# A change to a kernel

A Trainium2 kernel in raw Bass. Each change is traced through the code before it is run; then its result is given, and at the end why.

## The inputs

From the reference program:

~~~python
D_MODEL = 1024
BATCH = 1
SEQ = 512
DEPTH = 1
CHUNK = 64
Q_BLOCK = 128
EPS = 1e-6
GLA_HEADS = 4
GLA_DK = D_MODEL // 2 // GLA_HEADS
GLA_DV = D_MODEL // GLA_HEADS
GLA_GATE_RANK = 16
GLA_GATE_TEMP = 16.0
DSA_HEADS = 8
DSA_HEAD_DIM = 128
IDX_HEADS = 8
IDX_DIM = 64
TOPK_MAX = 256
N_GROUPS = 4
EXPERTS_PER_GROUP = 8
N_EXPERTS = N_GROUPS * EXPERTS_PER_GROUP
TOP_K_EXPERTS = 2
EXPERT_HIDDEN = D_MODEL // 2
GLA_QK_W = GLA_HEADS * GLA_DK
GLA_V_W = GLA_HEADS * GLA_DV
DSA_W = DSA_HEADS * DSA_HEAD_DIM
IN_SPLITS = (GLA_QK_W, GLA_QK_W, GLA_V_W, GLA_GATE_RANK, GLA_V_W,
             DSA_W, DSA_W, DSA_W, IDX_HEADS * IDX_DIM, IDX_DIM, IDX_HEADS,
             D_MODEL, D_MODEL)
IN_WIDTH = sum(IN_SPLITS)
kernel_name = "hybrid_gla_dsa_hiermoe_block"
_drawn_inputs = setup_inputs
def setup_inputs(seed: int = 0) -> dict:
    key = jax.random.key(seed)
    ks = jax.random.split(key, 24)
    f32 = jnp.float32
    L, D, F = DEPTH, D_MODEL, EXPERT_HIDDEN
    def nrm(k, shape, scale):
        return jax.random.normal(k, shape, f32) * scale
    return {
        "x": nrm(ks[0], (BATCH, SEQ, D), 1.0),
        "norm1_g": 1.0 + nrm(ks[1], (L, D), 0.05),
        "w_in": nrm(ks[2], (L, D, IN_WIDTH), D ** -0.5),
        "gla_w_a2": nrm(ks[3], (L, GLA_GATE_RANK, GLA_QK_W), GLA_GATE_RANK ** -0.5),
        "gla_b_a": nrm(ks[4], (L, GLA_QK_W), 0.02),
        "gla_norm_g": 1.0 + nrm(ks[5], (L, GLA_DV), 0.05),
        "dsa_q_norm_g": 1.0 + nrm(ks[6], (L, DSA_HEAD_DIM), 0.05),
        "dsa_k_norm_g": 1.0 + nrm(ks[7], (L, DSA_HEAD_DIM), 0.05),
        "idx_k_ln_g": 1.0 + nrm(ks[8], (L, IDX_DIM), 0.05),
        "idx_k_ln_b": nrm(ks[9], (L, IDX_DIM), 0.02),
        "w_branch_gla": nrm(ks[10], (L, GLA_V_W, D), GLA_V_W ** -0.5),
        "w_branch_dsa": nrm(ks[11], (L, DSA_W, D), DSA_W ** -0.5),
        "w_out": nrm(ks[12], (L, D, D), D ** -0.5),
        "norm2_g": 1.0 + nrm(ks[13], (L, D), 0.05),
        "w_router_group": nrm(ks[14], (L, D, N_GROUPS), D ** -0.5),
        "b_router_group": nrm(ks[15], (L, N_GROUPS), 0.01),
        "w_router_expert": nrm(ks[16], (L, D, N_EXPERTS), D ** -0.5),
        "b_router_expert": nrm(ks[17], (L, N_EXPERTS), 0.01),
        "w_exp_gate": nrm(ks[18], (L, N_EXPERTS, D, F), D ** -0.5),
        "w_exp_up": nrm(ks[19], (L, N_EXPERTS, D, F), D ** -0.5),
        "w_exp_down": nrm(ks[20], (L, N_EXPERTS, F, D), F ** -0.5),
    }
def setup_inputs(seed=0):
    import zlib
    import numpy as np
    out = dict(_drawn_inputs(seed))
    spreads = {}
    factors = {'gla_b_a': 5.175,
     'dsa_q_norm_g': 3.841,
     'dsa_k_norm_g': 3.947,
     'idx_k_ln_b': 3.817,
     'b_router_group': 31.508,
     'b_router_expert': 5.509}
    for name, (base, spread) in spreads.items():
        noise = np.random.default_rng([zlib.crc32(name.encode()), seed]).standard_normal(out[name].shape)
        drawn = base * np.exp(spread * noise) if base else spread * noise
        out[name] = __import__('jax').numpy.asarray(drawn.astype(out[name].dtype))
    for name, factor in factors.items():
        out[name] = (out[name] * factor).astype(out[name].dtype)
    return out
~~~

## The kernel

This version passes the check below. Parts that the changes do not touch are left out, as marked.

~~~python
from contextlib import ExitStack
import numpy as np
import concourse.bass as bass
from concourse import mybir
ALU = mybir.AluOpType
ACT = mybir.ActivationFunctionType
F32 = mybir.dt.float32
F32R = mybir.dt.float32r
BF16 = mybir.dt.bfloat16
I32 = mybir.dt.int32
U32 = mybir.dt.uint32
AX = mybir.AxisListType.X
# ... lines 13 to 22 left out
PIECE = 4096
class Steps:
# ... lines 25 to 30 left out
    def settle(self, n=None):
        self.eng.wait_ge(self.sem, self.base + (self.n if n is None else n))
def encoder_block(nc, x, norm1_g, w_in, gla_w_a2, gla_b_a, gla_norm_g, dsa_q_norm_g, dsa_k_norm_g,
# ... lines 34 to 45 left out
    NE = w_router_expert.shape[2]
# ... lines 47 to 50 left out
    T = S // P
    K = D // P
# ... lines 53 to 73 left out
    wgd = w_exp_gate[0].rearrange("e (p k) f -> e p k f", k=K)
    wud = w_exp_up[0].rearrange("e (p k) f -> e p k f", k=K)
    wgd_first, wud_first = [w[0, 0:2].rearrange("e (k p) f -> e p k f", k=K) for w in (w_exp_gate, w_exp_up)]
    wdd = w_exp_down[0].rearrange("e (h p c) d -> e p h c d", h=2, c=2)
    with ExitStack() as ctx:
# ... lines 79 to 122 left out
        AT, BT = [piece(i).rearrange("p (k t) -> p k t", k=K) for i in (9, 10)]
        AT_lo, BT_lo = [piece_r(i).rearrange("p (k t) -> p k t", k=K) for i in (9, 10)]
        AT_hi, BT_hi = [piece_r(i).rearrange("p (k t) -> p k t", k=K) for i in (3, 4)]
# ... lines 126 to 160 left out
        R = len(ring)
        w_place = [piece(i).rearrange("p (k f) -> p k f", k=K) for i in ring]
# ... lines 163 to 166 left out
        def both_of(e):
            i, j = ring[2 * e % R], ring[(2 * e + 1) % R]
            a, b = min(i, j), max(i, j)
            both = arena[:, a * PIECE:(b + 1) * PIECE].rearrange("p (q w) -> p q w", w=PIECE)[:, ::(b - a), :]
            return both.rearrange("p q (k f) -> p q k f", k=K), int(i > j)
# ... lines 172 to 189 left out
        before = sb("before", [P, P], BF16)
# ... lines 191 to 250 left out
        names = """setup_done g1_loaded wsm_loaded small_loaded ms_ready xn_ready xT_ready hT_hi_ready hT_lo_ready
            wsm_hi_ready wsm_lo_ready whi_ready wlo_ready AT_hi_ready AT_lo_ready BT_hi_ready BT_lo_ready
# ... lines 253 to 260 left out
            gu_part y_ready y_hi_ready y_lo_ready pick_ready comb_ps x_added
# ... lines 262 to 268 left out
        w_loaded = [sem(f"w_loaded{i}") for i in range(8)]
        wgu_loaded = [sem(f"wgu_loaded{i}") for i in range(R)]
# ... lines 271 to 274 left out
        N_IQ, N_GQ, N_GK, N_GV, N_GR, N_Q, N_DV, N_SA, N_END = [
            4 * b for b in (B_IQ, B_GQ, B_GK, B_GV, B_GR, B_Q, B_DV, B_SA, B_END)]
        Q_P = N_END
        Q_END = Q_P + 2 * K
        def pair_places(pair):
            b, second = divmod(pair, 2)
            if b in (B_GK, B_GV + 1, B_GR + 1):
                return 2 * 3 + second, 2 * 4 + second
            if b == B_DV:
                return 2 * 10 + 1 - second, 2 * 8 + 1 - second
            if pair == 2 * B_SA:
                return 2 * 5 + 1, 2 * 8
            return 2 * 1 + second, 2 * 2 + second
# ... lines 288 to 296 left out
        def loaded_at(q):
            if q < Q_P:
                return q % 8, q // 8 + 1
            return 4 + q % 4, Q_P // 8 + (q - Q_P) // 4 + 1
        loads_behind, user = [], {}
        for q in range(Q_END):
            place = (pair_places(q // 2)[0], q % 2)
            loads_behind.append(freed_by(user[place]) if place in user else 0)
            user[place] = q
        split_behind = list(loads_behind)
        split_behind[N_DV:N_DV + 4] = [N_DV - 2, N_DV - 2, N_DV - 1, N_DV - 1]
        split_behind[N_SA:N_SA + 2] = [N_DV + 4, N_DV + 4]
        LATER = tuple(range(1, T))
        ADMITTED = slice(P, S)
        def split_through(n):
            upto = n
            while upto < min(n + 4, Q_END - 1) and split_behind[upto + 1] <= n:
                upto += 1
            return upto
        SETUP_EPS, SETUP_WSM, SETUP_IDENT, SETUP_ALL, SETUP_TOKENS = 1, 2, 3, 4, 5
        KI_MEAN, KI_CEN, KI_SQ, KI_VAR = 1, 2, 3, 4
        TILES = 2 * T
        COMB_BANKS = (2, 3, 6)
        COPIED = {3: 0, TILES - 1: 4}
        ADDED = [j for j in range(TILES) if j not in COPIED]
        def last_added(j):
            return TILES * (PAIRS_E - 1) + ADDED.index(j) + 1
        LOTS_FROM = 24
# ... lines 325 to 330 stand in the diff
            p, q = divmod(e, 2)
            if p == 0:
# ... lines 333 to 339 stand in the diff
        assert NE % 3 == 2 and NE % 2 == 0
        UNITS = H * T
        SMALL_DMAS = 9
        def first_rows_T(k):
            return bank[2 + k % 6][:, k // 6 * P:(k // 6 + 1) * P]
        def index_units(n):
            u = 4 * (n - N_GQ - 1)
            return range(max(u, 0), min(max(u + 4, 0), (T - 1) * IH))
        GATE_PASSES = 3 * 2 * K
        early = [2] + [1] * UNITS + [0]
        late = [1] + [1 if u % 5 in (1, 3) else 0 for u in range(1, UNITS + 2)]
        first_pass = [0]
        for u in range(UNITS + 2):
            first_pass.append(min(first_pass[-1] + early[u] + late[u], GATE_PASSES))
        assert first_pass[-1] == GATE_PASSES
        def gate_tiles(u):
            return [p // 3 for p in range(first_pass[u], first_pass[u + 1]) if p % 3 == 2]
        block = ctx.enter_context(nc.Block())
        @block.sync
        def _(sp):
            def load_quarter(q, src):
                sp.dma_start(quarter(w_raw, q), src).then_inc(w_loaded[loaded_at(q)[0]], 16)
            for t in LATER:
                sp.dma_start(x_sb[:, t, :], xd[:, t, :]).then_inc(x_loaded[t], 16)
            sp.dma_start(x_sb[:, 0, :], xd[:, 0, :]).then_inc(x_loaded[0], 16)
            load_quarter(0, wind[:, :, O_IQ:O_IQ + P])
            with nc.allow_non_contiguous_dma(reason="a few narrow columns, once"):
                sp.dma_start(g1c[:, :], norm1_g[0].rearrange("(k p) -> p k", p=P)).then_inc(s["g1_loaded"], 16)
            load_quarter(1, wind[:, :, O_IQ + P:O_IQ + 2 * P])
# ... lines 369 to 373 left out
            for q in range(2, 4):
                load_quarter(q, wind[:, :, O_IQ + q * P:O_IQ + (q + 1) * P])
# ... lines 376 to 388 left out
            def load_next(q):
# ... lines 390 to 396 left out
                load_quarter(q, wind[:, :, at:at + P])
# ... lines 398 to 403 left out
            for f in range(2):
                for i, src in enumerate((pad_, pbd_)):
                    sp.wait_ge(s["acc_ready"], freed_by(Q_P + 2 * f + i - 4))
                    load_quarter(Q_P + 2 * f + i, src[:, :, f * P:(f + 1) * P])
            sp.wait_ge(s["acc_ready"], N_END)
            for hf in range(2):
                sp.dma_start(wout_sb[hf], woutd[:, :, hf * BLK:(hf + 1) * BLK]).then_inc(s["wout_loaded"], 16)
            with sp.Fori(0, K // 2 - 1) as g:
                for j in range(2):
                    sp.wait_ge(s["f_ready"], g * 2 + (j + 1))
                    for i, src in enumerate((pad_, pbd_)):
                        load_quarter(Q_P + 2 * j + i, src[:, :, bass.ds(g * (2 * P) + (j + 2) * P, P)])
            def load_down(e):
                sp.dma_start(wdn[e % 3], wdd[e]).then_inc(wdn_loaded[e % 3], 16)
            def load_down_half(e, h, c=slice(0, 2)):
                sp.dma_start(wdn_half(e, h)[:, c, :], wdd[e][:, h, c, :]).then_inc(wdn_loaded[e % 3], 16)
            for e in range(2):
                load_down_half(e, 0)
                load_down_half(e + 3, 1)
            sp.wait_ge(s["f_ready"], K)
            def expert(dram, e):
                return dram[bass.ds(e, 1)].rearrange("e p k f -> p (e k) f")
            def expert_down(e):
                return wdd[bass.ds(e, 1)].rearrange("e p h c d -> p (e h) c d")
            sp.dma_start(x2, xd).then_inc(s["x_again"], 16)
            CHUNKS = slice(0, K), slice(0, K // 2), slice(K // 2, K)
            def load(u, ks=CHUNKS[0]):
                if u // 2 < 2:
                    src = wud_first if u % 2 else wgd_first
# ... lines 433 to 441 stand in the diff
            sp.wait_ge(wout_lo_ready[0], K)
            sp.wait_ge(s["low_mix_used"], 1)
            load(2)
            sp.wait_ge(s["x_out_ready"], T)
            load(3)
            sp.wait_ge(s["low_mix_used"], 2)
            load(4)
            sp.wait_ge(s["x_out_ready"], T + 2)
            load_down_half(2, 0)
            sp.wait_ge(s["x_out_ready"], T + 3)
            load_down_half(2, 1, slice(0, 1))
            sp.wait_ge(s["x_out_ready"], 2 * T)
            load(5)
            load_down_half(2, 1, slice(1, 2))
            load(6)
            sp.wait_ge(s["lg_ps"], T)
            load_down_half(1, 1)
            sp.wait_ge(s["xg_T"], 1)
            sp.wait_ge(s["idx_ps"], 1)
            load_down_half(0, 1)
            for i in range(3):
                sp.wait_ge(s["gu_part"], i + 1)
                load(R, slice(2 * i, 2 * i + 2))
                load(R + 1, slice(2 * i, 2 * i + 2))
            sp.wait_ge(s["gu_ready"], 1)
            load(R, slice(6, K))
            load(R + 1, slice(6, K))
            sp.wait_ge(s["gu_part"], 4)
            load(R + 2, CHUNKS[1])
            load(R + 3, CHUNKS[1])
            sp.wait_ge(s["gu_ready"], 2)
            load(R + 2, CHUNKS[2])
            load(R + 3, CHUNKS[2])
            for e in range(4, NE - 1):
                if e > 4:
                    sp.wait_ge(s["gu_ready"], e - 2)
                    if e < LOTS_FROM:
                        load(2 * e + 1)
# ... lines 480 to 487 stand in the diff
                if e < NE - 2:
                    sp.wait_ge(s["y_ready"], e - 2)
                    if e == 4:
# ... lines 491 to 502 stand in the diff
                sp.wait_ge(s["y_ready"], NE)
                with sp.Fori(0, n_more) as t:
                    e = sp.value_load(own_i[0:1, bass.ds(t, 1)], min_val=0, max_val=NE - 1)
                    sp.wait_ge(s["y_ready"], t + NE)
                    sp.dma_start(w_place[0], expert(wgd, e)).then_inc(s["m_w"], 16)
                    sp.dma_start(w_place[1], expert(wud, e)).then_inc(s["m_w"], 16)
                    sp.dma_start(wdn[0], expert_down(e))\
                        .then_inc(s["m_w"], 16)
            for j in ADDED:
                hf, t = divmod(j, T)
                sp.wait_ge(s["x_added"], last_added(j))
                sp.dma_start(outd[:, t, hf * BLK:(hf + 1) * BLK], x2[:, t, hf * BLK:(hf + 1) * BLK])\
                    .then_inc(s["out_stored"], 16)
            sp.wait_ge(s["out_stored"], 16 * TILES)
        @block.tensor
        def _(pe):
            mm, tr = nc.tensor.matmul, nc.tensor.transpose
            def begin(n):
                if n >= 2:
                    pe.wait_ge(acc_free[n % 2], n // 2)
            def feature_pass(n, i):
                if i == 0:
                    begin(n)
                    pe.wait_ge(s["whi_ready"], n + 1)
                if i == 2:
                    pe.wait_ge(s["wlo_ready"], n + 1)
                w, h = quarter(w_lo if i == 2 else w_hi, n), hT_lo if i == 1 else hT_hi
                cols = ADMITTED if n < N_GQ else slice(0, S)
# ... lines 531 to 538 left out
            def token_tile(n):
# ... lines 540 to 543 left out
                for h, w in ((hT_hi, hi), (hT_lo, hi), (hT_hi, lo)):
                    if w is lo:
                        pe.wait_ge(s["wlo_ready"], 4 * b + 4)
                    for k in range(K):
                        last = mm(bank[n % 2][:, :], h[:, k, t * P:(t + 1) * P], w[:, :, k, :],
                                  start=(w is hi and h is hT_hi and k == 0), stop=(w is lo and k == K - 1))
# ... lines 550 to 558 left out
            def first_tile(w, h, k):
                return mm(bank[0][:, ADMITTED], quarter(w, 0)[:, k, :], h[:, k, ADMITTED],
                          start=(w is w_hi and h is hT_hi and k == 0), stop=(w is w_lo and k == K - 1))
# ... lines 562 to 583 left out
            for w, h in ((wsm_hi, hT_hi), (wsm_lo, hT_hi), (wsm_hi, hT_lo)):
                for k in range(K):
                    last = mm(bank[6][0:SMALL, :], w[:, k, :], h[:, k, :],
                              start=(w is wsm_hi and h is hT_hi and k == 0), stop=(h is hT_lo and k == K - 1))
# ... lines 588 to 603 left out
            def index_logits(u):
                i, h = u // IH + 1, u % IH
                n, half = (i + 1) * P, slice(h % 2 * ID, h % 2 * ID + ID)
# ... lines 607 to 651 left out
            def pair_kv(t, two):
# ... lines 653 to 659 left out
                for h in (2 * two, 2 * two + 1):
                    for c in range(2):
                        rows = slice(c * CHUNK, (c + 1) * CHUNK)
# ... lines 663 to 666 left out
            def pair_out(t):
# ... lines 668 to 670 left out
                for h in range(GH):
                    for c in range(2):
                        rows = slice(c * CHUNK, (c + 1) * CHUNK)
# ... lines 674 to 736 left out
            def branch_pass(f, i, part):
                src_hi, src_lo, which = ((AT_hi, AT_lo, "AT"), (BT_hi, BT_lo, "BT"))[i]
                q = Q_P + 2 * f + i
                place = Q_P + 2 * (f % 2) + i
# ... lines 741 to 814 left out
            PASSES = (HIGH, LOW_MIX, LOW_W), (LOW_MIX, LOW_W, HIGH)
            def out_pass(n, i, ks):
                hf, t = divmod(n, T)
                m, w = ((mix_hi, wout_hi[hf]), (mix_lo, wout_hi[hf]), (mix_hi, wout_lo[hf]))[i]
                first, last_one = i == PASSES[hf][0], i == PASSES[hf][-1]
                if n >= 4 and first:
# ... lines 821 to 823 left out
                for k in ks:
                    if t == 0 and first:
# ... lines 826 to 830 left out
                    last = mm(bank[4 + n % 4][:, :], m[:, k, t, :], w[:, k, :],
                              start=(first and k == 0), stop=(last_one and k == K - 1))
# ... lines 833 to 857 left out
            def first_rows(t, ks=range(K)):
# ... lines 859 to 862 left out
                if t == 0:
                    pe.wait_ge(s["x2_ready"], 2 * T if K - 1 in ks else T + 1)
                for k in ks:
# ... lines 866 to 873 left out
            router_logits(T - 1, 1)
            ranks(T - 2)
            first_rows(0, range(4, K))
            first_rows(1)
            first_rows(T - 2, range(4))
            ranks(T - 1)
            first_rows(T - 2, range(4, K))
            for j in range(T):
                last = mm(bank[3][:, 0:NE], ones_b[:, :], mask_b[:, j, :],
                          start=(j == 0), stop=(j == T - 1))
            last.then_inc(s["counts_ready"], 1)
            first_rows(T - 1)
            pe.wait_ge(s["placed"], T)
            for t in range(T):
                tokens_of_slots(t)
            def slot_scales():
                pe.wait_ge(s["rsg_ready"], 1)
                for t in range(T):
                    for k in range(TOP_E):
                        for half in range(2):
                            last = mm(bank[2][half * WIDE:(half + 1) * WIDE, 0:2 * NE], in_slot[:, t, k, :],
                                      rsg[:, k, t].rearrange("p v e -> p (v e)"),
                                      start=(t == 0 and k == 0), stop=(t == T - 1 and k == TOP_E - 1))
                last.then_inc(s["slot_sc_ps"], 1)
            def gather_transposes(b, done, ks=range(K)):
                for k in ks:
                    last = tr(bank[4 + k // 4 * 3][:, k % 4 * P:(k % 4 + 1) * P],
# ... lines 901 to 912 stand in the diff
                last.then_inc(done, 1)
            def hidden_transposes(done):
                for c in range(2):
                    last = tr(bank[5][:, c * P:(c + 1) * P], hid.rearrange("p (q c) -> p c q", c=2)[:, c, :], ident[:, :])
                last.then_inc(done, 1)
            def down(onto, halves, q, done):
                for k in range(F // P):
                    for hf in range(2):
                        half = (hf + q) % 2
                        last = mm(onto[half * WIDE:(half + 1) * WIDE, :], hidT[:, k % 2, k // 2, :],
                                  halves[k // 2][:, k % 2, hf * 512:(hf + 1) * 512], start=(k == 0), stop=(k == F // P - 1))
                last.then_inc(done, 1)
            def combine_tile(onto, picked, hi, lo, t, done):
                mm(onto, picked[:, t * P:(t + 1) * P], hi, start=True, stop=False)
                mm(onto, picked[:, t * P:(t + 1) * P], lo, start=False, stop=True).then_inc(done, 1)
            def combine(tiles):
                for c in tiles:
                    p, j = divmod(c, TILES)
                    hf, t = divmod(j, T)
                    if t == 0:
                        pe.wait_ge(s["pick_ready"], 2 * p + hf + 1)
                        pe.wait_ge(s["y_lo_ready"], 4 * p + 4 if hf else 4 * p + 3)
                    if c >= 3:
                        pe.wait_ge(s["x_added"], c - 2)
                    combine_tile(bank[COMB_BANKS[c % 3]][:, :], pick[hf], y_hi[p % 2][hf], y_lo[p % 2][hf], t, s["comb_ps"])
            def combine_last():
                p = PAIRS_E - 1
                pe.wait_ge(s["x_added"], TILES * p)
                for j, b in COPIED.items():
                    hf, t = divmod(j, T)
                    mm(bank[b][:, :], ident[:, :], x2[:, t, hf * BLK:(hf + 1) * BLK], start=True, stop=False)
                for j in range(TILES):
                    hf, t = divmod(j, T)
                    if t == 0:
                        pe.wait_ge(s["pick_ready"], 2 * p + hf + 1)
                        pe.wait_ge(s["y_lo_ready"], 4 * p + 4 if hf else 4 * p + 3)
                    b = COPIED[j] if j in COPIED else COMB_BANKS[ADDED.index(j) % 3]
                    if j not in COPIED and ADDED.index(j) >= 3:
                        pe.wait_ge(s["x_added"], last_added(ADDED[ADDED.index(j) - 3]))
                    cols = slice(t * P, (t + 1) * P)
                    mm(bank[b][:, :], pick[hf][:, cols], y_hi[p % 2][hf], start=j not in COPIED, stop=False)
                    mm(bank[b][:, :], pick[hf][:, cols], y_lo[p % 2][hf], start=False, stop=True)\
                        .then_inc(s["comb_ps"], 1)
            def product(e):
                gate, up = 2 * e, 2 * e + 1
                up_loaded = wgu_loaded[up % R], wgu_loads(up)
                pe.wait_ge(wgu_loaded[gate % R], wgu_loads(gate))
                if e < LOTS_FROM:
# ... lines 961 to 967 stand in the diff
                gather_transposes(p % 2, s["xg_T"], ks)
            def transposes_of(e):
                pe.wait_ge(s["hid_ready"], e + 1)
                hidden_transposes(s["hidT_ps"])
            def down_of(e):
                pe.wait_ge(s["hidT_ready"], e + 1)
                pe.wait_ge(wdn_loaded[e % 3], wdn_loads(e))
                if e >= 1 and y_bank(e) is bank[1]:
                    pe.wait_ge(s["y_lo_ready"], 2 * e)
                down(y_bank(e), [wdn_half(e, h) for h in range(2)], e % 2, s["y_ready"])
            product(0)
            slot_scales()
            product(1)
            for e in range(2):
                transposes_of(e)
                next_rows(1, range(e * K // 2, (e + 1) * K // 2))
# ... lines 984 to 996 stand in the diff
                combine(third)
            n_more = pe.value_load(own_i[0:1, MORE:MORE + 1], min_val=0, max_val=MORE)
            with pe.If(n_more > 0):
                pe.wait_ge(s["x_added"], TILES * (PAIRS_E - 1))
                pe.wait_ge(s["y_lo_ready"], 2 * NE)
                with pe.Fori(0, n_more) as t:
                    pe.wait_ge(s["m_xg"], t * 16 + 16)
                    gather_transposes(0, s["xg_T"])
                    pe.wait_ge(s["m_w"], t * 48 + 48)
                    pe.wait_ge(s["he_ready"], t + (NE + 1))
                    gate_up(bank[0], both_of(0)[0], 0, s["gu_ready"])
                    pe.wait_ge(s["hid_ready"], t + (NE + 1))
                    hidden_transposes(s["hidT_ps"])
                    pe.wait_ge(s["hidT_ready"], t + (NE + 1))
                    down(bank[1], [wdn[0][:, h] for h in range(2)], 0, s["y_ready"])
                    pe.wait_ge(s["y_lo_ready"], t * 2 + (2 * NE + 2))
                    pe.wait_ge(s["m_pick"], t * 2 + 2)
                    for j in range(TILES):
                        hf, i = divmod(j, T)
                        if j >= 3:
                            pe.wait_ge(s["m_added"], t * TILES + (j - 2))
                        combine_tile(bank[COMB_BANKS[j % 3]][:, :], m_pick[hf], y_hi[0][hf], y_lo[0][hf], i, s["m_comb"])
                    pe.wait_ge(s["m_added"], t * TILES + TILES)
            combine_last()
        @block.scalar
        def _(act):
# ... lines 1023 to 1035 left out
            done = [1]
            def split_hi(upto):
                while done[0] <= min(upto, Q_END - 1):
                    q = done[0]
                    act.wait_ge(w_loaded[loaded_at(q)[0]], 16 * loaded_at(q)[1])
# ... lines 1041 to 1043 left out
                    done[0] += 1
# ... lines 1045 to 1074 left out
            def evict_tokens(n, first, dst, func=ACT.Copy):
                half, t = divmod(n - first, T)
# ... lines 1077 to 1119 left out
            def evict_out(t, hf):
                act.wait_ge(s["oT_ready"], 2 * t + hf + 1)
                A(AT[:, 4 * hf:4 * hf + 4, t * P:(t + 1) * P],
# ... lines 1123 to 1149 left out
                evict_tokens(n, N_DV, dv)
                if n == N_DV:
                    root(2 * H - 1)
                if n in (N_DV + 1, N_DV + 2):
                    evict_out(T - 1, n - N_DV - 1)
            def gate_tile(n):
                before_tile(N_SA + n)
                act.wait_ge(s["acc_ready"], N_SA + n + 1)
                A(gates[n // K][:, n % K], by_token_tile(bank[n % 2][:, :]), ACT.Exp, scale=-1.0)\
                    .then_inc(acc_free[n % 2], 1)
            def hi_of(dst, src, k, done_):
                A(dst[:, k], src[:, k], ACT.Copy).then_inc(s[done_], 1)
            act.wait_ge(s["AT_ready"], 2 * T)
            for u in range(UNITS + 2):
                if u < UNITS:
                    n = (u % T + 1) * P
                    act.wait_ge(s["lmax_ready"], u + 1)
                    A(prob[u % 3][:, 0:n], prob[u % 3][:, 0:n], ACT.Exp, bias=nmx[:, u:u + 1],
                      scale=float(HD) ** -0.5, accum_out=psm[:, u:u + 1]).then_inc(s["prob_ready"], 1)
                if u >= 2:
                    v = u - 2
                    n = (v % T + 1) * P
                    act.wait_ge(s["pT_ready"], v + 1)
                    if v >= 3:
                        act.wait_ge(s["av_done"], v - 2)
                    A(probT[v % 3][:, 0:n], bank[4 + v % 2][:, 0:n], ACT.Copy).then_inc(s["pT_evicted"], 1)
                    if v % T == 0 and v >= T:
# ... lines 1177 to 1186 stand in the diff
            act.wait_ge(s["av_done"], UNITS)
            A(BT[:, H - 1, :], bank[6 + (H - 1) % 2][:, :], ACT.Copy).then_inc(s["BT_ready"], 1)
            act.wait_ge(s["BT_ready"], H)
            hi_of(BT_hi, BT, H - 1, "BT_hi_ready")
            split_hi(Q_P + 3)
            for f in range(K):
                split_hi(Q_P + 2 * f + 5)
                if f >= 1:
                    act.wait_ge(s["mix_ready"], f)
                    hi_of(mix_hi, mixT, f - 1, "mix_hi_ready")
            act.wait_ge(s["AT_used"], 1)
            for hf in range(2):
                act.wait_ge(s["wout_loaded"], 16 * (hf + 1))
                for k in range(K):
                    hi_of(wout_hi[hf], wout_sb[hf], k, "wout_hi_ready")
                if hf == 0:
                    act.wait_ge(s["f_ready"], K)
                    act.wait_ge(s["mix_ready"], K)
                    hi_of(mix_hi, mixT, K - 1, "mix_hi_ready")
            rows = x2_rows.rearrange("(t p) d -> p t d", p=P)
            def mean_square_of_x2(t, hf):
                act.wait_ge(s["x2_ready"], T * hf + t + 1)
                if t or hf:
                    act.wait_ge(s["h2_ms"], T * hf + t + hf)
                A(squares, x2[:, t, hf * BLK:(hf + 1) * BLK], ACT.Square, scale=float(D) ** -0.5,
                  accum_out=(ms if hf else ms_first)[:, t:t + 1]).then_inc(s["h2_ms"], 1)
            def root_of_x2(t):
# ... lines 1214 to 1216 left out
                act.wait_ge(s["x2T_ps"], T * hf + t + 1)
                A(x2T[:, 4 * hf:4 * hf + 4, t * P:(t + 1) * P],
                  bank[hf][:, :].rearrange("p (k t) -> p k t", k=4), ACT.Copy).then_inc(s["x2T_ready"], 1)
            for t in range(T):
                mean_square_of_x2(t, 0)
            act.wait_ge(s["h2_ms"], T)
            A(ms_first[:, :], ms_first[:, :], ACT.Identity, bias=eps[:, 0:1]).then_inc(s["h2_ms"], 1)
            act.dma_start(rows[:, :, 0:BLK], x2[:, :, 0:BLK]).then_inc(s["x2_stored"], 16)
            for t in range(T):
                evict_x2T(t, 0)
            for t in range(T):
                act.wait_ge(s["x2_ready"], T + t + 1)
                evict_x2T(t, 1)
                act.dma_start(rows[:, t, BLK:D], x2[:, t, BLK:D]).then_inc(s["x2_stored"], 16)
                mean_square_of_x2(t, 1)
                root_of_x2(t)
            act.wait_ge(s["exps_in"], 1)
            A(tg[:, :, :], tg[:, :, :], ACT.Exp).then_inc(s["exps_out"], 1)
            A(wt[:, 1, :], wt[:, 1, :], ACT.Exp).then_inc(s["exps_out"], 1)
            def high_parts(onto, b, q, done):
                for hf in range(2):
                    half = (hf + q) % 2
                    rows = slice(half * WIDE, (half + 1) * WIDE)
                    A(y_hi[b][hf][rows, :], onto[rows, :], ACT.Copy).then_inc(done, 1)
            act.wait_ge(s["slot_sc_ready"], 1)
            def silu(e):
                act.wait_ge(s["gu_ready"], e + 1)
# ... lines 1244 to 1255 stand in the diff
                    act.wait_ge(s["comb_ps"], TILES * (p - 1))
                high_parts(y_bank(e), p % 2, q, s["y_hi_ready"])
            n_more = act.value_load(own_i[0:1, MORE:MORE + 1], min_val=0, max_val=MORE)
            with act.If(n_more > 0):
                act.wait_ge(s["comb_ps"], TILES * (PAIRS_E - 1))
                with act.Fori(0, n_more) as t:
                    act.wait_ge(s["m_xg"], t * 16 + 16)
                    A(m_scratch[0:WIDE, :], xg[0][0:WIDE, :], ACT.Square, scale=float(D) ** -0.5,
                      accum_out=m_ms[0:WIDE, :]).then_inc(s["m_sq"], 1)
                    act.wait_ge(s["m_sq"], t + 1)
                    A(m_ms[0:WIDE, :], m_ms[0:WIDE, :], ACT.Sqrt, bias=eps[0:WIDE, 0:1]).then_inc(s["m_root"], 1)
                    act.wait_ge(s["gu_ready"], t + (NE + 1))
                    act.wait_ge(s["m_rs"], t * 3 + 3)
                    A(silu_g, gate_half(0), ACT.Silu, scale=m_sc[:, 0:1]).then_inc(s["silu_ready"], 1)
                    act.wait_ge(s["hidT_ps"], t + (NE + 1))
                    A(hidT, bank[5][:, 0:HALF].rearrange("p (c h s) -> p c h s", c=2, h=2), ACT.Copy)\
                        .then_inc(s["hidT_ready"], 1)
                    act.wait_ge(s["y_ready"], t + (NE + 1))
                    high_parts(bank[1], 0, 0, s["y_hi_ready"])
            for i, (j, b) in enumerate(COPIED.items()):
                hf, t = divmod(j, T)
                act.wait_ge(s["comb_ps"], TILES * (PAIRS_E - 1) + j + 1)
                A(x2[:, t, hf * BLK:(hf + 1) * BLK], bank[b][:, :], ACT.Copy).then_inc(s["act_s"], 1)
                act.wait_ge(s["act_s"], 2 * T + i + 1)
                act.dma_start(outd[:, t, hf * BLK:(hf + 1) * BLK], x2[:, t, hf * BLK:(hf + 1) * BLK])\
                    .then_inc(s["out_stored"], 16)
            act.wait_ge(s["out_stored"], 16 * TILES)
        @block.vector
        def _(dve):
# ... lines 1285 to 1305 left out
            for k in range(K):
                lo_of_rows(K, k, slice(0, P), first_rows_T(k))
# ... lines 1308 to 1558 left out
            def evict_gathered(q, done, g2=g2w):
# ... lines 1560 to 1564 left out
                last.then_inc(done, 1)
# ... lines 1566 to 1646 left out
            st.settle()
            st.did(V.tensor_scalar(tabf[:, :, :], tabf[:, :, :], float(ROWS), None, ALU.add))
            st.settle()
            V.tensor_copy(tab_more[:, :, :], tabf[:, :, :]).then_inc(s["own_ready"], 1)
            dve.wait_ge(s["slot_sc_ps"], 1)
            V.tensor_copy(slot_sc[:, :, :], bank[2][:, 0:2 * NE].rearrange("p (v e) -> p v e", v=2))\
                .then_inc(s["slot_sc_ready"], 1)
            dve.wait_ge(s["slot_sc_ready"], 1)
            dve.wait_ge(s["setup_done"], SETUP_TOKENS)
            def add_tile(j, picture):
                hf, t = divmod(j, T)
                return V.tensor_tensor(x2[:, t, hf * BLK:(hf + 1) * BLK], picture,
                                       x2[:, t, hf * BLK:(hf + 1) * BLK], ALU.add)
            def add_combined(tiles):
                for c in tiles:
                    dve.wait_ge(s["comb_ps"], c + 1)
                    if c >= TILES:
                        dve.wait_ge(s["x_added"], c - TILES + 1)
                    add_tile(c % TILES, bank[COMB_BANKS[c % 3]][:, :]).then_inc(s["x_added"], 1)
            def pick_tokens(p):
                for hf in range(2):
                    V.tensor_scalar(pick[hf], tok_iota, tok_pair[:, hf, p:p + 1], None, ALU.is_equal)\
                        .then_inc(s["pick_ready"], 1)
            def low_part(onto, b, q, hf, done):
                half = (hf + q) % 2
                rows = slice(half * WIDE, (half + 1) * WIDE)
                V.tensor_tensor(y_lo[b][hf][rows, :], onto[rows, :], y_hi[b][hf][rows, :].bitcast(F32), ALU.subtract)\
# ... lines 1674 to 1680 stand in the diff
            def low_parts(e):
                for hf in range(2):
                    dve.wait_ge(s["y_hi_ready"], 2 * e + hf + 1)
                    low_part(y_bank(e), e // 2 % 2, e % 2, hf, s["y_lo_ready"])
            gated(0)
            gated(1)
            low_parts(0)
            dve.wait_ge(s["xg_T"], 2)
            for q in range(2):
                evict_gathered(q, s["he_ready"])
            low_parts(1)
            pick_tokens(0)
            for e in range(2, NE - 2):
                p, q = divmod(e, 2)
                gated(e)
                if p + 1 < PAIRS_E:
                    dve.wait_ge(s["xg_T"], p + 2)
                    evict_gathered(q, s["he_ready"])
                first, second, third = combined_in(e)
                add_combined(first + second + third)
# ... lines 1701 to 1714 stand in the diff
            with dve.If(n_more > 0):
                dve.wait_ge(s["x_added"], TILES * (PAIRS_E - 1))
                with dve.Fori(0, n_more) as t:
                    dve.wait_ge(s["xg_T"], t + (PAIRS_E + 1))
                    evict_gathered(0, s["he_ready"])
                    V.tensor_copy(tok_more[0:WIDE, 0:1], row_more[0:WIDE, 0:1])
                    V.tensor_copy(tok_more[WIDE:P, 1:2], row_more[WIDE:P, 0:1]).then_inc(s["m_rs"], 1)
                    dve.wait_ge(s["m_root"], t + 1)
                    V.reciprocal(m_sc[0:WIDE, 0:1], m_ms[0:WIDE, :])
                    V.reciprocal(m_sc[WIDE:P, 0:1], m_ms[0:WIDE, :]).then_inc(s["m_rs"], 1)
                    dve.wait_ge(s["m_rs"], t * 3 + 2)
                    V.tensor_tensor(m_sc[:, 1:2], m_sc[:, 0:1], row_more[:, 1:2].bitcast(F32), ALU.mult)\
                        .then_inc(s["m_rs"], 1)
                    for hf in range(2):
                        V.tensor_scalar(m_pick[hf], tok_iota, tok_more[:, hf:hf + 1], None, ALU.is_equal)\
                            .then_inc(s["m_pick"], 1)
                    dve.wait_ge(s["m_rs"], t * 3 + 3)
                    dve.wait_ge(s["silu_ready"], t + (NE + 1))
                    V.scalar_tensor_tensor(hid, up_half(0), m_sc[:, 1:2], silu_g,
                                           ALU.mult, ALU.mult).then_inc(s["hid_ready"], 1)
                    for hf in range(2):
                        dve.wait_ge(s["y_hi_ready"], t * 2 + (2 * NE + hf + 1))
                        low_part(bank[1], 0, 0, hf, s["y_lo_ready"])
                    for j in range(TILES):
                        dve.wait_ge(s["m_comb"], t * TILES + (j + 1))
                        add_tile(j, bank[COMB_BANKS[j % 3]][:, :]).then_inc(s["m_added"], 1)
# ... lines 1741 to 1746 left out
        def _(pool):
# ... lines 1748 to 1778 left out
            def split_lo(first, end):
                for q in range(first, end):
# ... lines 1781 to 1783 left out
            pool.wait_ge(w_loaded[0], 16)
# ... lines 1785 to 1837 left out
            def head_lo(which, k):
                src, lo, hi = (AT, AT_lo, AT_hi) if which == "AT" else (BT, BT_lo, BT_hi)
# ... lines 1840 to 1843 left out
            for u in range(UNITS + 2):
# ... lines 1845 to 1847 left out
                if u >= T and u % T == 0:
                    head_lo("AT", u // T - 1)
# ... lines 1850 to 1852 left out
            split_lo(split, Q_P + 4)
            split_lo(Q_P + 4, Q_END)
# ... lines 1855 to 1860 left out
            def scatter(entries, k, t, end, done):
                pool.indirect_dma_start(
                    out=row_token, out_offset=bass.IndirectOffsetOnAxis(ap=entries[:, k, t:t + 1], axis=0),
                    in_=entry[:, k, t, :], in_offset=None, bounds_check=end - 1, oob_is_err=False)\
                    .then_inc(done, 16)
# ... lines 1866 to 1877 left out
            def gather(sl, tokens, done):
                pool.indirect_dma_start(
                    out=xg[sl], out_offset=None, in_=x2_rows,
                    in_offset=bass.IndirectOffsetOnAxis(ap=tokens, axis=0),
                    bounds_check=S - 1, oob_is_err=False).then_inc(done, 16)
# ... lines 1883 to 1927 left out
~~~

## The check

Each version is built for the chip and then run in the instruction-level simulator with its race detector on. The run must end, and the outputs must be finite and agree with the reference within bounds. A version can fail by a data race, a semaphore race, a deadlock, NaN or inf, wrong values, a read of memory that it has not written, or a refusal by the build. The simulator fills memory that was never written with NaN and refuses most reads of bytes that still belong to an earlier tile.

## Change 1, to the kernel above

~~~diff
--- before.py
+++ after.py
@@ -325,6 +325,12 @@
         LOTS = {R: 4, R + 1: 4, R + 2: 2, R + 3: 2, **{u: 2 for u in range(2 * LOTS_FROM, 2 * NE)}}
         def wgu_loads(u):
             return 16 * sum(LOTS.get(v, 1) for v in range(u % R, u + 1, R))
+        def second_quarter_loaded(e):
+            return w_loaded[e % 3]
+        def fourth_quarter_loaded(e):
+            return w_loaded[4 + e % 3]
+        def quarter_loads(e, projections):
+            return 16 * projections + 32 * ((e - LOTS_FROM) // 3 + 1)
         def wdn_loads(e):
             return 16 * (e // 3 + 3)
         def combined_in(e):
@@ -333,7 +339,7 @@
                 return [], [], []
             tiles = list(range(TILES * (p - 1), TILES * p))
             if p == PAIRS_E - 1:
-                return ([], tiles[6:], []) if q else (tiles[:3], tiles[3:4], tiles[4:6])
+                return (tiles[5:7], tiles[7:], []) if q else (tiles[:3], tiles[3:4], tiles[4:5])
             tiles = tiles[T * q:T * q + T]
             first = 2 if q else 0
             return tiles[:first], tiles[first:first + 1], tiles[first + 1:]
@@ -433,9 +439,15 @@
                 else:
                     src = wud if u % 2 else wgd
                 sp.dma_start(w_place[u % R][:, ks, :], src[u // 2][:, ks, :]).then_inc(wgu_loaded[u % R], 16)
-            def load_both(e, ks, u):
-                sp.dma_start(w_place[2 * e % R][:, ks, :], wgd[e][:, ks, :]).then_inc(wgu_loaded[u % R], 16)
-                sp.dma_start(w_place[(2 * e + 1) % R][:, ks, :], wud[e][:, ks, :]).then_inc(wgu_loaded[u % R], 16)
+            def load_quarter(e, i, landed):
+                ks = slice(2 * i, 2 * i + 2)
+                sp.dma_start(w_place[2 * e % R][:, ks, :], wgd[e][:, ks, :]).then_inc(landed, 16)
+                sp.dma_start(w_place[(2 * e + 1) % R][:, ks, :], wud[e][:, ks, :]).then_inc(landed, 16)
+            def load_quarters(e):
+                load_quarter(e, 0, wgu_loaded[2 * e % R])
+                load_quarter(e, 1, second_quarter_loaded(e))
+                load_quarter(e, 2, wgu_loaded[(2 * e + 1) % R])
+                load_quarter(e, 3, fourth_quarter_loaded(e))
             sp.wait_ge(s["mix_ready"], K)
             load(0)
             load(1)
@@ -480,8 +492,7 @@
                     if e + 1 < LOTS_FROM:
                         load(2 * e + 2)
                     if e >= LOTS_FROM:
-                        load_both(e, CHUNKS[1], 2 * e)
-                        load_both(e, CHUNKS[2], 2 * e + 1)
+                        load_quarters(e)
                 if e == 4:
                     sp.wait_ge(s["y_ready"], 1)
                     load_down_half(3, 0)
@@ -491,12 +502,12 @@
                         load_down_half(4, 0)
                     else:
                         load_down(e)
+            sp.wait_ge(s["y_ready"], NE - 4)
+            load_down(NE - 2)
             sp.wait_ge(s["gu_ready"], NE - 3)
-            load_both(NE - 1, CHUNKS[1], 2 * NE - 2)
-            load_both(NE - 1, CHUNKS[2], 2 * NE - 1)
-            for e in (NE - 2, NE - 1):
-                sp.wait_ge(s["y_ready"], e - 2)
-                load_down(e)
+            load_quarters(NE - 1)
+            sp.wait_ge(s["y_ready"], NE - 3)
+            load_down(NE - 1)
             sp.wait_ge(s["own_ready"], 1)
             n_more = sp.value_load(own_i[0:1, MORE:MORE + 1], min_val=0, max_val=MORE)
             with sp.If(n_more > 0):
@@ -901,12 +912,12 @@
                               xg[b].rearrange("p (q k) -> p k q", k=K)[:, k, :], ident[:, :])
                 if K - 1 in ks:
                     last.then_inc(done, 1)
-            def gate_up(onto, both, q, done, parts=(), second_lot=None):
+            def gate_up(onto, both, q, done, parts=(), quarters=None):
                 for k in range(K):
                     if k in parts:
                         last.then_inc(s["gu_part"], 1)
-                    if k == K // 2 and second_lot is not None:
-                        pe.wait_ge(*second_lot)
+                    if quarters is not None and k in (2, 4, 6):
+                        pe.wait_ge(*quarters[k // 2 - 1])
                     for hf in range(2):
                         last = mm(onto[hf * WIDE:(hf + 1) * WIDE, :], hTe[q][:, k, :],
                                   both[:, :, k, hf * HALF:(hf + 1) * HALF], start=(k == 0), stop=(k == K - 1))
@@ -961,7 +972,8 @@
                     pe.wait_ge(*up_loaded)
                 pe.wait_ge(s["he_ready"], e + 1)
                 gate_up(product_bank(e), both_of(e)[0], e % 2, s["gu_ready"], {0: (2, 4, 6), 1: (4,)}.get(e, ()),
-                        up_loaded if e >= LOTS_FROM else None)
+                        ((second_quarter_loaded(e), quarter_loads(e, (Q_P + 4) // 8)), up_loaded,
+                         (fourth_quarter_loaded(e), quarter_loads(e, Q_P // 8 + (Q_END - Q_P) // 4))) if e >= LOTS_FROM else None)
             def next_rows(p, ks=range(K)):
                 pe.wait_ge(s["he_ready"], 2 * p)
                 pe.wait_ge(xg_loaded[p % 2], 16 * ((p + 1) // 2))
@@ -984,13 +996,10 @@
                 down_of(e)
             for e in range(2, NE):
                 first, second, third = combined_in(e)
-                if e < NE - 1:
-                    product(e)
+                product(e)
                 if e % 2 == 0 and e < NE - 2:
                     next_rows(e // 2 + 1)
                 combine(first)
-                if e == NE - 2:
-                    product(NE - 1)
                 transposes_of(e)
                 combine(second)
                 down_of(e)
@@ -1177,10 +1186,10 @@
                         act.wait_ge(s["av_done"], v)
                         h = v // T - 1
                         A(BT[:, h, :], bank[6 + h % 2][:, :], ACT.Copy).then_inc(s["BT_ready"], 1)
+                if u >= T and u % T == 0:
+                    hi_of(AT_hi, AT, u // T - 1, "AT_hi_ready")
                 for n in gate_tiles(u):
                     gate_tile(n)
-                if u >= T and u % T == 0:
-                    hi_of(AT_hi, AT, u // T - 1, "AT_hi_ready")
                 if u > T and u % T == 2 and u // T - 1 < H - 1:
                     act.wait_ge(s["BT_ready"], u // T)
                     hi_of(BT_hi, BT, u // T - 1, "BT_hi_ready")
@@ -1244,12 +1253,12 @@
                 A(silu_g, gate_half(e), ACT.Silu, scale=slot_sc[:, 0, e:e + 1]).then_inc(s["silu_ready"], 1)
             for e in range(NE):
                 p, q = divmod(e, 2)
-                if e not in (1, NE - 1):
+                if e != 1:
                     silu(e)
                 act.wait_ge(s["hidT_ps"], e + 1)
                 A(hidT, bank[5][:, 0:HALF].rearrange("p (c h s) -> p c h s", c=2, h=2), ACT.Copy)\
                     .then_inc(s["hidT_ready"], 1)
-                if e in (0, NE - 2):
+                if e == 0:
                     silu(e + 1)
                 act.wait_ge(s["y_ready"], e + 1)
                 if p >= 2:
@@ -1674,7 +1683,7 @@
                     .then_inc(done, 1)
             def gated(e):
                 dve.wait_ge(s["silu_ready"], e + 1)
-                if e in (1, NE - 1):
+                if e == 1:
                     dve.wait_ge(s["hidT_ps"], e)
                 V.scalar_tensor_tensor(hid, up_half(e), slot_sc[:, 1, e:e + 1], silu_g,
                                        ALU.mult, ALU.mult).then_inc(s["hid_ready"], 1)
@@ -1701,14 +1710,12 @@
                 if q == 1:
                     pick_tokens(p)
                 low_parts(e)
-            first, second, third = combined_in(NE - 2)
-            gated(NE - 2)
-            add_combined(first)
-            gated(NE - 1)
-            add_combined(second + third)
-            low_parts(NE - 2)
-            first, second, third = combined_in(NE - 1)
-            add_combined(first + second + third)
+            for e in (NE - 2, NE - 1):
+                first, second, third = combined_in(e)
+                gated(e)
+                add_combined(first + second + third)
+                if e == NE - 2:
+                    low_parts(e)
             pick_tokens(PAIRS_E - 1)
             low_parts(NE - 1)
             n_more = dve.value_load(own_i[0:1, MORE:MORE + 1], min_val=0, max_val=MORE)
~~~

### Trace

1. Hunks in order.
 - Helpers `second_quarter_loaded` (`w_loaded[e % 3]`), `fourth_quarter_loaded` (`w_loaded[4 + e % 3]`) and `quarter_loads`.
 - `combined_in` re-splits the last eight tiles, 112 to 119.
 - SP: `load_both` becomes a new `load_quarter`/`load_quarters`, and the tail reorders `load_down(30)`, expert 31's weights and `load_down(31)`.
 - PE: `gate_up` waits at k = 2, 4, 6; `product` passes three pairs; `product(31)` moves after expert 30.
 - ACT: `hi_of(AT_hi, ...)` goes ahead of `gate_tiles(u)`; `silu(31)` returns to its own trip.
 - DVE: `gated` loses its `hidT_ps` wait for 31; the last two experts become a loop.

2. Does the second `load_quarter` in the same Python function capture earlier calls? The old two-argument form is called for projection quarters and through `load_next`, all printed before `def load(u...)`. `Fori` bodies are traced where they stand. The rebinding comes after the branch-weight loop, so no old call sees it.

3. Are the base counts right? `loaded_at(q)` gives `q % 8, q // 8 + 1` for q < `Q_P`, where `Q_P` is a multiple of 4. If `Q_P % 8` is 4, semaphores 0 to 3 received `Q_P//8 + 1` loads; if it is 0, `Q_P//8`. `(Q_P + 4)//8` matches both. Semaphores 4 to 7 received `Q_P//8` plus the branch quarters: four before the Fori and 3*4 inside, 16 = 2K, four each. `Q_P // 8 + (Q_END - Q_P) // 4` is `Q_P//8 + 4`, in agreement. The body of `load_next` is left out, but `loaded_at` fixes its count.

4. New increments: each quarter issues two DMAs, 32 in all. e=24 gives base+32 on `w_loaded[0]` and `[4]`; e=27 gives base+64; e=30 gives base+96. e=31 uses indices 1 and 5, after 25 and 28, also base+96. `32 * ((e - LOTS_FROM) // 3 + 1)` yields 32, 64, 96 and 96.

5. Can another expert's DMA satisfy one of these waits? The Trainium skill's DMA page warns that two DMAs in flight on one semaphore can fill each other's count. Expert e+3 is issued only after `gu_ready >= e+1`, when `product(e)` has passed all its waits. The two DMAs within a quarter are both covered by the full count. Old ACT waits on `w_loaded` precede `f_ready >= K`, which SP waited for long before. No semaphore race here.

6. `wgu_loaded` counts: quarter 0 adds two DMAs to the gate's semaphore and quarter 2 two to the up's, which is the 2 that `LOTS` states for units from 48. The printed load sequence fixes R = 7: units 0 to 6, then R to R+3 = 10, then 11 and 12 at e=5. Unit 48 replaces 41 (expert 20) and 49 replaces 42 (expert 21); `gu_ready >= 22` covers both. Units 62 and 63 replace 55 and 56 (experts 27, 28), covered by `gu_ready >= 29`. Their later chunks read by `gate_up` at k=2, 4 and 6 match slices 2:4, 4:6 and 6:8.

7. Down weights: `load_down(30)` uses slot 0, last read by expert 27; `y_ready >= 28` covers it. `load_down(31)` uses slot 1, last read by 28; `y_ready >= 29` covers it. Does the new order block? `down(27)` needs nothing beyond earlier loads, and `down(28)` precedes `product(29)`, so SP always advances.

8. Last experts on PE: product 30, tiles 112, 113, 114, transposes 30, tile 115, down 30, tile 116; product 31, tiles 117, 118, transposes 31, tile 119, down 31. DVE: gated 30, adds 112 to 116, `low_parts(30)`, gated 31, adds 117 to 119. Tile 116 waits for `x_added >= 114`; its add waits for `comb_ps >= 117`, which needs down 30. That needs `hidT_ready` 31 from ACT and at most `y_lo_ready >= 60`, from expert 29. ACT's `high_parts(30)` waits for `comb_ps >= 112`, already met. Tile 118 needs `x_added >= 116`. Transposes 31 need gated 31, which needs silu 31 and product 31. The chain is acyclic.

9. Is `hid` overwritten while transposes 30 read it, with the `hidT_ps` wait gone? `gated(31)` waits for silu 31, which waits for `gu_ready` 32. Product 31 now follows transposes 30 on PE, and the TensorE page says matmuls complete in program order. Similarly `silu_g` is free, since transposes 30 waited for `hid_ready >= 31`. `hidT` is rewritten only after ACT waited for `y_ready >= 31`, and bank 5 only after down 30 saw `hidT_ready`.

10. Could product 31 overwrite y of expert 30 before `low_parts(30)`? The definitions of `product_bank` and `y_bank` are left out. The passing order issued product 31 ahead of down 30, with nothing ordering down 30 after `gated(31)`'s read, so those two banks had to be distinct; this change leaves the functions alone. Down 31 follows `hid_ready >= 32`, and DVE finishes `low_parts(30)` before that, whichever bank y uses. Combine banks 2, 3 and 6 were likewise already live beside both.

11. `pick` is rewritten by `pick_tokens(15)` after the add of 119, hence after `comb_ps >= 120`. Pair 14's y buffers use parity 0 while experts 30 and 31 write parity 1. DVE and PE take the same tile order, and the eight tiles are each covered once.

12. ACT's earlier `hi_of`: at u=4 the old code first handled gate tile 2 (pass 8). The new one writes AT_hi, piece 3, ahead of that. Could a projection weight still live there? `pair_places` puts only the GK, GV+1 and GR+1 pairs in pieces 3 and 4, all before Q; the SA and branch pairs sit elsewhere. ACT has already waited for acc through `N_SA + 2`. AT itself was gated by `AT_ready >= 2 * T`. Readiness only comes sooner for the readers, so nothing blocks.

13. Forecast: every count and buffer reuse closes. The riskiest new access is the quarter-wise matmul read, closed by `pe.wait_ge(*quarters[k // 2 - 1])` with matching counts; the unseen bank functions are the remaining doubt. A pass is expected.

Verdict before the run: it passes the check (chance of passing: 90 in 100).

### Result

The version passed the check.

## Why change 1 passed

A near version failed with a semaphore race:

~~~text
SemaphoreRace: PE (I-5186) waits for semaphore $233 w_loaded0 >= 160, which can be met by SP (I-400) (incremented it to 160) and also by SP (I-401) (incremented it to 176): on hardware the wait may pass after either.
~~~

From that version to this one:

~~~diff
--- before.py
+++ after.py
@@ -973,5 +973,5 @@
                 pe.wait_ge(s["he_ready"], e + 1)
                 gate_up(product_bank(e), both_of(e)[0], e % 2, s["gu_ready"], {0: (2, 4, 6), 1: (4,)}.get(e, ()),
-                        ((second_quarter_loaded(e), quarter_loads(e, Q_P // 8)), up_loaded,
+                        ((second_quarter_loaded(e), quarter_loads(e, (Q_P + 4) // 8)), up_loaded,
                          (fourth_quarter_loaded(e), quarter_loads(e, Q_P // 8 + (Q_END - Q_P) // 4))) if e >= LOTS_FROM else None)
             def next_rows(p, ks=range(K)):
~~~

The easiest place to break is the reuse of `w_loaded`. These semaphores already hold counts from the projection and branch quarters, and PE's new waits at k = 2 and k = 6 must add exactly those.

`loaded_at` spreads projection quarters by `q % 8`. In whole 512-column blocks the input widths make `N_END` 68, so `Q_P` is 68 and `Q_P % 8` is 4. Semaphores 0 to 3 therefore took nine loads and end at 144. `(Q_P + 4) // 8` gives 9, and expert 24 waits for 144 + 32 = 176, both DMAs of its second quarter.

The near version used `Q_P // 8`, which is 8, so expert 24 waited for 160. The message shows I-400 raising `w_loaded0` to 160 and I-401 raising it to 176. They are likely the gate and up DMAs of that quarter. The rule comes from the message: different increments can meet that wait. The DMA page adds why this matters: two DMAs in flight on one semaphore can fill each other's count, so a value short of the full sum does not prove the first has landed.

For the fourth quarter, semaphores 4 to 7 took 8 + 4 = 12 loads, and the code adds exactly that. Later reuse is ordered: expert e+3's loads are issued after `gu_ready` reaches e+1, past all waits of `product(e)`.

On a chip. No chip run of this version is shown, and a pass in the simulator leaves that open.

The trace in hindsight. Steps 3 to 5 decided it. They derived the base count for both parities of `Q_P // 4`, matched it to `(Q_P + 4)//8`, and covered both DMAs of each quarter. The near version's message bears out the base of 144 on `w_loaded0` and the hazard named in step 5.

Step 3 relied on `loaded_at` for the left-out body of `load_next`. Step 10 inferred distinct banks from the old order, since `product_bank` and `y_bank` are not printed. The pass settles for the simulator that the bank use, the moved `product(31)` and the earlier `hi_of` cause no reported fault.

To carry over. When new DMAs reuse semaphores that earlier loads left non-zero, count the earlier loads on each semaphore index separately, remainder of the round-robin included, and make the wait equal the full sum of all DMAs it must cover.
